# A change to a kernel

A Trainium2 kernel in Tile for eight cores. Each change is traced through the code before it is run; then its result is given, and at the end why.

## The inputs

From the reference program:

~~~python
D_MODEL = 1024
BATCH = 1
SEQ = 1024
DEPTH = 1
GRID_W = 64
N_MEM = 256
BRANCH_W = 256
N_BRANCH = 5
NA_HEADS = 4
NA_HD = 64
NA_KH = 8
NA_KW = 16
DA_HEADS = 4
DA_QK = 32
DA_V = 64
Q_BLOCK = 128
ALIBI_BASE = 8.0
POOL_WINDOWS = (2, 4, 8, 16)
POOL_GROUPS = 4
POOL_GC = 64
SG_CHUNK = 128
SG_GROUPS = 4
SG_GC = 64
MEM_HEADS = 4
MEM_HD = 64
N_SLABS = 15
SLAB_COLS = N_SLABS * BRANCH_W
IN_COLS = SLAB_COLS + N_BRANCH * D_MODEL
EPS = 1e-6
kernel_name = "gated_parallel_hybrid_encoder"
_first_inputs = setup_float32
_narrow_inputs = setup_float32
~~~

The reference program's inputs, by name, type and shape, before any split over the cores:

~~~text
x: bfloat16 [1, 1024, 1024]
mem: bfloat16 [1, 256, 1024]
norm_g: bfloat16 [1, 1024]
w_in: bfloat16 [1, 1024, 8960]
b_gate: bfloat16 [1, 5, 1024]
a_qn_g: bfloat16 [1, 64]
a_kn_g: bfloat16 [1, 64]
a_rpb: bfloat16 [1, 4, 15, 31]
b_qn_g: bfloat16 [1, 32]
b_kn_g: bfloat16 [1, 32]
b_lam_q1: bfloat16 [1, 32]
b_lam_k1: bfloat16 [1, 32]
b_lam_q2: bfloat16 [1, 32]
b_lam_k2: bfloat16 [1, 32]
b_sub_g: bfloat16 [1, 64]
c_w: bfloat16 [1, 4, 64, 64]
c_scale: bfloat16 [1, 256]
d_ln_g: bfloat16 [1, 256]
d_ln_b: bfloat16 [1, 256]
d_ws: bfloat16 [1, 4, 128, 128]
d_bs: bfloat16 [1, 4, 128]
m_norm_g: bfloat16 [1, 1024]
m_wkv: bfloat16 [1, 1024, 512]
m_qn_g: bfloat16 [1, 64]
m_kn_g: bfloat16 [1, 64]
w_branch: bfloat16 [1, 5, 256, 1024]
w_out: bfloat16 [1, 1024, 1024]
~~~

## The kernel

This version passes the check below.

~~~python
import numpy as np
import concourse.bass as bass
from concourse import mybir
from concourse.libnrt import get_dma_mask_from_physical
from concourse.replica_groups import CoreAddress, logical_to_physical_core_id
BF = mybir.dt.bfloat16
F32 = mybir.dt.float32
FH = mybir.dt.float16
A = mybir.AluOpType
AF = mybir.ActivationFunctionType
X = mybir.AxisListType.X
EPS = 1e-6
NEG = -1e30
PAD = 8
U0 = 896
ALIAS = {"wout": "xt", "MK": "xt", "tg": "wS", "acc": "mt", "wBd": "memT"}
SIZE = {"xt": 8192, "wS": 6144, "mt": 2048, "memT": 2048}
def input_shard_spec():
    return {}
def _tables():
    mask = np.full((2, 128, 4, 12, 64), NEG, np.float32)
    for half in range(2):
        for t in range(4):
            for rp in range(2):
                r = 8 * half + 2 * t + rp
                rs = min(max(r - 4, 0), 8)
                for c in range(64):
                    cs = min(max(c - 8, 0), 48)
                    for kr in range(12):
                        if rs <= kr + 4 * half < rs + 8:
                            mask[half, rp * 64 + c, t, kr, cs:cs + 16] = 0.0
    inv = np.zeros((8, 512), np.float32)
    for core in range(8):
        w = 2 << (core >> 1)
        t = np.arange(512) + 512 * (core & 1)
        lo = np.clip(t - w // 2, 0, 1023)
        hi = np.clip(t - w // 2 + w - 1, 0, 1023)
        inv[core] = 1.0 / (hi - lo + 1)
    blk = np.zeros((128, 128), np.float32)
    blk[:64, :64] = 1 / 64
    blk[64:96, 64:96] = 1 / 32
    blk[96:, 96:] = 1 / 32
    blk64 = np.zeros((128, 128), np.float32)
    blk64[:64, :64] = 1 / 64
    blk64[64:, 64:] = 1 / 64
    ident = np.eye(128, dtype=np.float32)
    slopes = np.array([[(2.0 ** (-2.0 * (i // 2 + 1)))] for i in range(8)], np.float32)
    return mask.reshape(2, 128, 3072)[:, ::-1], inv, blk, blk64, ident, slopes
def kernel(tc, ins, outs):
    import ml_dtypes
    nc = tc.nc
    bf = ml_dtypes.bfloat16
    mask, inv, blk, blk64, ident, slopes = _tables()
    t_mask = nc.inline_tensor(mask.astype(bf), name="t_mask")
    t_inv = nc.inline_tensor(inv, name="t_inv")
    t_mats = nc.inline_tensor(np.stack([ident, blk, blk64, ident[::-1]], 1).astype(bf), name="t_mats")
    t_slope = nc.inline_tensor(slopes, name="t_slope")
    scratch = nc.dram_tensor("rpb_pad", [24, 160], BF)
    def rv(eng, expr, lo, hi):
        return nc.s_assert_within(eng.snap(expr), lo, hi, skip_runtime_bounds_check_because="partition id is below 8")
    sp, act, pool_e = nc.sync, nc.scalar, nc.gpsimd
    p_sp = sp.partition_id()
    sp_h = rv(sp, p_sp >> 1, 0, 3)
    sp_half = rv(sp, p_sp & 1, 0, 1)
    pe_c = nc.tensor.partition_id()
    pe_half = rv(nc.tensor, pe_c & 1, 0, 1)
    pe_par = rv(nc.tensor, pe_c >> 2, 0, 1)
    p_dv = nc.vector.partition_id()
    dv_half = rv(nc.vector, p_dv & 1, 0, 1)
    dv_w2 = rv(nc.vector, 1 << (p_dv >> 1), 1, 8)
    x2 = ins["x"][0]
    w2 = ins["w_in"][0]
    ov = outs[0][0]
    from contextlib import ExitStack
    with ExitStack() as es:
        cp = es.enter_context(tc.sbuf_pool(name="cp", bufs=1))
        wk = es.enter_context(tc.sbuf_pool(name="wk", bufs=2))
        pp = es.enter_context(tc.psum_pool(name="pp", bufs=1))
        def psum(tag, shape, dt=F32, bufs=1):
            return pp.tile(shape, dt, name=tag, tag=tag, bufs=bufs)
        def mm():
            return psum("mm", [128, 512], F32, 2)
        def ss(shape=(128, 1024), dt=F32):
            return psum("s", list(shape), dt, 2)
        def tps(dt=BF):
            return psum("tp", [128, 1024], dt, 1)
        shared = {}
        def const(name, shape, dt):
            tag = ALIAS.get(name, name)
            if tag in SIZE:
                t = shared.setdefault(tag, None) or cp.tile([128, SIZE[tag]], BF, name=tag, tag=tag)
                shared[tag] = t
                n = int(np.prod(shape[1:])) * (2 if dt == F32 else 1)
                f = t[:, 0:n]
                f = f if dt == BF else f.bitcast(dt)
                if len(shape) == 3:
                    f = f.rearrange("p (a b) -> p a b", a=shape[1])
                if len(shape) == 4:
                    f = f.rearrange("p (a b c) -> p a b c", a=shape[1], b=shape[2])
                if len(shape) == 5:
                    f = f.rearrange("p (a b c d) -> p a b c d", a=shape[1], b=shape[2], c=shape[3])
                return f
            return cp.tile(shape, dt, name=name, tag=tag)
        mats = const("mats", [128, 4, 128], BF)
        xt = const("xt", [128, 8, 1024], BF)
        xv = x2.rearrange("(a p) n -> p a n", p=128)
        gcol = const("gcol", [128, 2, 8], BF)
        rz = const("rz", [24, 160], BF)
        nhalf = const("nhalf", [128, 8], F32)
        epsc = const("epsc", [128, 1], F32)
        cols = const("cols", [128, 8], BF)
        ht = const("ht", [128, 8, 1024 + 2 * PAD], FH)
        nc.vector.memset(cols[:], 0.0)
        nc.vector.memset(cols[0:64, 4:5], 1.0)
        pool_e.memset(nhalf[:], -0.5)
        pool_e.memset(epsc[:], EPS)
        pool_e.memset(rz[:], 0.0)
        sp.dma_start(out=xt[:, 0], in_=xv[:, 0])
        act.dma_start(out=mats[:], in_=t_mats[:, :, :])
        act.dma_start(out=gcol[:, 0], in_=ins["norm_g"][0].rearrange("(a p) -> p a", p=128))
        sp.dma_start(out=xt[:, 1], in_=xv[:, 1])
        for i in range(2, 8, 2):
            sp.dma_start(out=xt[:, i:i + 2], in_=xv[:, i:i + 2])
        ident_b, blk_b, blk64_b, flip_b = (mats[:, i, :] for i in range(4))
        ident_ht = const("ident_h", [128, 128], FH)
        ident_h = ident_ht[:]
        def col(eng, src, p0, n, j):
            eng.dma_start(out=cols[p0:p0 + n, j:j + 1], in_=src.rearrange("(p o) -> p o", o=1))
        col(pool_e, ins["a_kn_g"][0], 0, 64, 1)
        col(pool_e, ins["b_kn_g"][0], 64, 32, 1)
        col(pool_e, ins["b_kn_g"][0], 96, 32, 1)
        col(pool_e, ins["a_qn_g"][0], 0, 64, 0)
        col(pool_e, ins["b_qn_g"][0], 64, 32, 0)
        col(pool_e, ins["b_qn_g"][0], 96, 32, 0)
        wS = const("wS", [128, 8, 6, 2, 64], BF)
        wv = w2[:, 0:3840].rearrange("(a p) (s c) -> p a s c", p=128, c=256)
        def load_pair(j, s0, step):
            for i in range(2):
                sp.dma_start(out=wS[:, :, j, i], in_=wv[:, :, s0 + step * i, bass.ds(sp_h * 64, 64)])
        def wpair(k, j):
            return wS[:, k, j].rearrange("p a b -> p (a b)")
        load_pair(1, 1, 4)
        load_pair(0, 0, 4)
        load_pair(2, 2, 4)
        mt = const("mt", [128, 2, 1024], BF)
        sp.dma_start(out=mt[:], in_=ins["mem"][0].rearrange("(a p) d -> p a d", p=128))
        wkv = const("wkv", [128, 8, 2, 64], BF)
        for s in range(2):
            sp.dma_start(out=wkv[:, :, s], in_=ins["m_wkv"][0].rearrange("(a p) (s c) -> p a s c", p=128, c=256)[:, :, s, bass.ds(sp_h * 64, 64)])
        load_pair(4, 8, 5)
        colf = const("colf", [128, 8], F32)
        gcf = const("gcf", [128, 2, 8], F32)
        pool_e.memset(ht[:, :, 0:PAD], 0.0)
        pool_e.memset(ht[:, :, 1024 + PAD:], 0.0)
        ssx = const("ssx", [128, 10], F32)
        rx = const("rx", [128, 10], F32)
        def rms_rows(src, j):
            junk = wk.tile([128, 1024], BF, name="junk", tag="junk", bufs=1)
            act.activation(junk[:], src, AF.Square, accum_out=ssx[:, j:j + 1])
            nc.vector.tensor_scalar(ssx[:, j:j + 1], ssx[:, j:j + 1], 1.0 / 1024, EPS, A.mult, A.add)
            pool_e.tensor_tensor(rx[:, j:j + 1], ssx[:, j:j + 1], nhalf[:, 0:1], A.pow)
            nc.vector.tensor_scalar(src.bitcast(FH), src, rx[:, j:j + 1], None, A.mult)
        def scaled_copy(eng, dst, src, sc):
            if eng is act:
                act.activation(dst, src, AF.Copy, scale=sc)
            else:
                nc.vector.tensor_scalar(dst, src, sc, None, A.mult)
        nc.vector.tensor_copy(ident_ht[:], mats[:, 0])
        nc.vector.tensor_copy(gcf[:, 0], gcol[:, 0])
        for g in range(4):
            for i in range(2):
                rms_rows(xt[:, 2 * g + i], 2 * g + i)
            tp = ss((128, 8, 256), FH)
            for i in range(2):
                for k in range(8):
                    nc.tensor.transpose(tp[:, k, 128 * i:128 * i + 128], xt[:, 2 * g + i, 128 * k:128 * k + 128].bitcast(FH), ident_h)
            for k in range(8):
                scaled_copy(act if k == 7 else nc.vector, ht[:, k, PAD + 256 * g:PAD + 256 * g + 256], tp[:, k], gcf[:, 0, k:k + 1])
        own = PAD + pe_half * 512
        nc.vector.tensor_copy(colf[:, 0:2], cols[:, 0:2])
        nc.vector.tensor_scalar(colf[0:64, 0:1], colf[0:64, 0:1], 0.125, None, A.mult)
        nc.vector.tensor_scalar(colf[64:128, 0:1], colf[64:128, 0:1], 32 ** -0.5, None, A.mult)
        def norm_cols(ps, n, gain, out, blkm, lo=0, hi=128):
            sq = wk.tile([128, 512], BF, name="sq", tag="sq")
            act.activation(sq[lo:hi, :n], ps, AF.Square)
            ms = mm()
            nc.tensor.matmul(ms[lo:hi, :n], lhsT=blkm[lo:hi, lo:hi], rhs=sq[lo:hi, :n], start=True, stop=True)
            ln = wk.tile([128, 528], F32, name="ln", tag="f512", bufs=3)
            act.activation(ln[lo:hi, :n], ms[lo:hi, :n], AF.Ln, bias=epsc[lo:hi, 0:1])
            act.activation(ln[lo:hi, :n], ln[lo:hi, :n], AF.Exp, scale=-0.5)
            nc.vector.scalar_tensor_tensor(out, ps, gain, ln[lo:hi, :n], A.mult, A.mult)
        kT = const("kT", [128, 1024], FH)
        qT = const("qT", [128, 512], FH)
        v = const("v", [128, 8, 128], BF)
        def kproj(t):
            ps = mm()
            for k in range(8):
                nc.tensor.matmul(ps[:], lhsT=wpair(k, 1), rhs=ht[:, k, PAD + 512 * t:PAD + 512 * t + 512], start=k == 0, stop=k == 7)
            norm_cols(ps[:], 512, colf[:, 1:2], kT[:, 512 * t:512 * t + 512], blk_b)
        def vproj(t):
            ps = mm()
            for i in range(4):
                for k in range(8):
                    nc.tensor.matmul(ps[:, 128 * i:128 * i + 128], lhsT=ht[:, k, PAD + 128 * (4 * t + i):PAD + 128 * (4 * t + i) + 128], rhs=wpair(k, 2), start=k == 0, stop=k == 7)
            nc.vector.tensor_copy(v[:, 4 * t:4 * t + 4].rearrange("p a b -> p (a b)"), ps[:])
        kproj(0)
        kproj(1)
        ps = mm()
        for k in range(8):
            nc.tensor.matmul(ps[:], lhsT=wpair(k, 0), rhs=ht[:, k, bass.ds(own, 512)], start=k == 0, stop=k == 7)
        norm_cols(ps[:], 512, colf[:, 0:1], qT[:], blk_b)
        vproj(0)
        vproj(1)
        pool_e.dma_start(out=gcol[:, 1], in_=ins["m_norm_g"][0].rearrange("(a p) -> p a", p=128))
        col(pool_e, ins["m_qn_g"][0], 64, 64, 2)
        col(pool_e, ins["m_kn_g"][0], 64, 64, 3)
        col(pool_e, ins["b_sub_g"][0], 64, 64, 4)
        lamb = const("lamb", [128, 4, 32], BF)
        for j, n in enumerate(("b_lam_q1", "b_lam_k1", "b_lam_q2", "b_lam_k2")):
            pool_e.dma_start(out=lamb[:, j], in_=ins[n][0].partition_broadcast(128))
        lng = const("lng", [128, 2, 256], BF)
        pool_e.dma_start(out=lng[:, 0], in_=ins["d_ln_g"][0].partition_broadcast(128))
        pool_e.dma_start(out=lng[:, 1], in_=ins["d_ln_b"][0].partition_broadcast(128))
        bsb = const("bsb", [128, 4], BF)
        pool_e.dma_start(out=bsb[:], in_=ins["d_bs"][0].rearrange("g p -> p g"))
        slp = const("slp", [128, 1], F32)
        sp.dma_start(out=slp[:], in_=t_slope[bass.ds(p_sp, 1), 0].partition_broadcast(128))
        U = const("U", [128, U0 + 1024], F32)
        pool_e.iota(U[:], pattern=[[-1, U0 + 1024]], base=U0, channel_multiplier=1, allow_small_or_imprecise_dtypes=True)
        act.activation(U[:], U[:], AF.Abs, scale=slp[:, 0:1])
        nc.vector.tensor_copy(gcf[:, 1], gcol[:, 1])
        nc.vector.tensor_copy(colf[:, 2:5], cols[:, 2:5])
        nc.vector.tensor_scalar(colf[64:128, 2:3], colf[64:128, 2:3], 0.125, None, A.mult)
        nc.vector.tensor_scalar(colf[64:128, 4:5], colf[64:128, 4:5], 0.8, None, A.mult)
        sp.dma_start(out=scratch[:, :], in_=rz[:])
        sp.dma_start(out=scratch[bass.ds(4 + 4 * sp_half, 15), 48:79], in_=ins["a_rpb"][0][bass.ds(sp_h, 1)].rearrange("o a b -> (o a) b"))
        load_pair(3, 3, 4)
        NB = const("NB", [128, 4, 12, 64], BF)
        MK = const("MK", [128, 3072], BF)
        for t in range(4):
            for rp in range(2):
                src = bass.AP(tensor=scratch[:, :].tensor, offset=(11 - 2 * t - rp) * 160, ap=[[1, 64], [160, 12], [1, 64]])
                sp.dma_start(out=NB[64 - 64 * rp:128 - 64 * rp, t], in_=src)
        sp.dma_start(out=MK[:], in_=t_mask[bass.ds(sp_half, 1)].rearrange("o p f -> (o p) f"))
        NBf = NB[:].rearrange("p a b c -> p (a b c)")
        pool_e.tensor_tensor(NBf, NBf, MK[:], A.add)
        load_pair(5, 9, 5)
        invt = const("invt", [64, 512], F32)
        sp.dma_start(out=invt[:], in_=t_inv[bass.ds(p_sp, 1)].rearrange("o f -> (o f)").partition_broadcast(64))
        cwb = const("cwb", [64, 64], BF)
        sp.dma_start(out=cwb[:], in_=ins["c_w"][0][bass.ds(sp_h, 1)].rearrange("o c e -> (o c) e"))
        sp.dma_start(out=cols[0:64, 5:6], in_=ins["c_scale"][0].rearrange("(h p) -> h p", p=64)[bass.ds(sp_h, 1)].rearrange("o p -> p o"))
        nc.vector.tensor_copy(colf[:, 5:6], cols[:, 5:6])
        wsb = const("wsb", [128, 4, 128], BF)
        sp.dma_start(out=wsb[:], in_=ins["d_ws"][0].rearrange("g p s -> p g s"))
        wD = const("wD", [128, 8, 768], BF)
        wdv = w2[:, 2560:3328].rearrange("(a p) n -> p a n", p=128)
        for i in range(2):
            sp.dma_start(out=wD[:, 4 * i:4 * i + 4], in_=wdv[:, 4 * i:4 * i + 4])
        wG = const("wG", [128, 8, 5, 128], BF)
        gv = w2[:, 3840:8960].rearrange("(a p) (i n) -> p a i n", p=128, n=1024)
        GORD = (2, 4, 3, 0, 1)
        for i in GORD:
            sp.dma_start(out=wG[:, :, i], in_=gv[:, :, i, bass.ds(p_sp * 128, 128)])
        bgb = const("bgb", [128, 5], BF)
        sp.dma_start(out=bgb[:], in_=ins["b_gate"][0].rearrange("i (s n) -> s n i", n=128)[bass.ds(p_sp, 1)].rearrange("o n i -> (o n) i"))
        bgf = const("bgf", [128, 5], F32)
        nc.vector.tensor_scalar(bgf[:], bgb[:], 0.5, None, A.mult)
        wbv = ins["w_branch"][0]
        wBab = const("wBab", [128, 4, 1024], BF)
        wBcm = const("wBcm", [128, 4, 1024], BF)
        for tile_, lo, br in ((wBcm, 0, 2), (wBcm, 64, 4)):
            sp.dma_start(out=tile_[lo:lo + 64], in_=wbv[br].rearrange("(h p) n -> p h n", p=64))
        for tile_, lo, br in ((wBab, 0, 0), (wBab, 64, 1)):
            sp.dma_start(out=tile_[lo:lo + 64], in_=wbv[br].rearrange("(h p) n -> p h n", p=64))
        wout = const("wout", [128, 8, 1024], BF)
        sp.dma_start(out=wout[:], in_=ins["w_out"][0].rearrange("(a p) n -> p a n", p=128))
        xo = const("xo", [128, 2, 512], BF)
        xov = x2.rearrange("(half pc r j) n -> pc half j r n", half=2, pc=2, r=8)
        for pc in range(2):
            for nh in range(2):
                for hf in range(2):
                    src = xov[pc, hf, :, bass.ds(p_sp, 1), 512 * nh:512 * nh + 512].rearrange("j o n -> j (o n)")
                    sp.dma_start(out=xo[64 * nh + 32 * hf:64 * nh + 32 * hf + 32, pc], in_=src)
        lm = const("lm", [128, 8], F32)
        lj = const("lj", [128, 32], F32)
        for j in range(2):
            nc.vector.tensor_tensor_reduce(lj[:], lamb[:, 2 * j], lamb[:, 2 * j + 1], 1.0, 0.0, A.mult, A.add, lm[:, j:j + 1])
        act.activation(lm[:, 2:4], lm[:, 0:2], AF.Exp)
        nc.vector.tensor_tensor(lm[:, 4:5], lm[:, 3:4], lm[:, 2:3], A.subtract)
        nc.vector.tensor_scalar(lm[:, 4:5], lm[:, 4:5], 0.2, None, A.subtract)
        memT = const("memT", [128, 8, 256], FH)
        for i in range(2):
            rms_rows(mt[:, i], 8 + i)
        for kq in range(2):
            tp = tps(FH)
            tpv = tp[:].rearrange("p (k n) -> p k n", n=256)
            for k in range(4):
                for i in range(2):
                    kk = 4 * kq + k
                    nc.tensor.transpose(tpv[:, k, 128 * i:128 * i + 128], mt[:, i, 128 * kk:128 * kk + 128].bitcast(FH), ident_h)
            for k in range(4):
                kk = 4 * kq + k
                scaled_copy(nc.vector if k % 2 else act, memT[:, kk], tpv[:, k], gcf[:, 1, kk:kk + 1])
        mkT = const("mkT", [128, 256], FH)
        ps = mm()
        for k in range(8):
            nc.tensor.matmul(ps[64:128, 0:256], lhsT=wkv[:, k, 0], rhs=memT[:, k], start=k == 0, stop=k == 7)
        norm_cols(ps[64:128, 0:256], 256, colf[64:128, 3:4], mkT[64:128, :], blk64_b, 64, 128)
        mv = const("mv", [128, 2, 64], BF)
        ps = mm()
        for i in range(2):
            for k in range(8):
                nc.tensor.matmul(ps[:, 64 * i:64 * i + 64], lhsT=memT[:, k, 128 * i:128 * i + 128], rhs=wkv[:, k, 1], start=k == 0, stop=k == 7)
        nc.vector.tensor_copy(mv[:].rearrange("p a b -> p (a b)"), ps[:, 0:128])
        wBd = const("wBd", [128, 2, 1024], BF)
        sp.dma_start(out=wBd[:], in_=wbv[3].rearrange("(h p) n -> p h n", p=128))
        mqT = const("mqT", [128, 512], FH)
        cxs = const("cxs", [64, 528], F32)
        cs = const("cs", [64, 530], F32)
        ones = const("ones", [64, 528], BF)
        pool_e.memset(ones[:], 1.0)
        pool_e.memset(cs[:, 0:1], 0.0)
        p5 = ss()
        for g in range(2):
            for k in range(8):
                nc.tensor.matmul(p5[:, 512 * g:512 * g + 264], lhsT=wpair(k, 4), rhs=ht[:, k, bass.ds(pe_half * 512 + 264 * g, 264)], start=k == 0, stop=k == 7)
        p5v = p5[:].rearrange("p (g n) -> p g n", g=2)
        act.activation(cxs[:].rearrange("p (g n) -> p g n", g=2), p5v[0:64, :, 0:264], AF.Copy)
        mqs = wk.tile([128, 528], F32, name="mqs", tag="f512", bufs=3)
        nc.vector.tensor_copy(mqs[64:128].rearrange("p (g n) -> p g n", g=2), p5v[64:128, :, 0:264])
        norm_cols(mqs[64:128, 8:520], 512, colf[64:128, 2:3], mqT[64:128, :], blk64_b, 64, 128)
        RG = [list(range(8))]
        yab = [const(f"yab{i}", [128, 256], BF) for i in range(2)]
        yab_all = [const(f"yab_all{i}", [128, 8, 32], BF) for i in range(2)]
        ycm = [const(f"ycm{i}", [128, 256], BF) for i in range(2)]
        ycm_all = [const(f"ycm_all{i}", [128, 8, 32], BF) for i in range(2)]
        yd8 = const("yd8", [128, 8, 64], BF)
        yd_all = const("yd_all", [128, 8, 64], BF)
        tg_ = const("tg", [128, 4, 8, 192], BF)
        tg = [tg_[:, 0], tg_[:, 1], tg_[:, 2, :, 0:128], tg_[:, 3, :, 0:128]]
        g_all = [const(f"g_all{i}", [128, 8, 192 if i < 2 else 128], BF) for i in range(4)]
        oc = [const(f"oc{i}", [128, 512], BF) for i in range(2)]
        og = const("og", [128, 2, 8, 512], BF)
        dsts = [t[:] for t in (*yab_all, *ycm_all, yd_all, *g_all, og)]
        cc = es.enter_context(tc.collective(replica_groups=RG, shared_outs=dsts, sems=11))
        def a2a(sem, dst, src):
            cc.remote_dma_broadcast_einops(dst, src, remote_sem=cc.sems[sem], rearrange="R p S f -> S p R f")
            cc.wait_inc(cc.sems[sem], 16, acquire=[dst])
        GSET = ((2, 4, 3), (0, 1))
        htp = [ht[:, k, PAD:PAD + 1024].rearrange("p (f c q) -> p c f q", f=2, c=2) for k in range(8)]
        def gates(st, pc):
            buf = tg[2 * st + pc].rearrange("p s (i f j) -> p i f s j", f=2, j=32)
            for n, i in enumerate(GSET[st]):
                ps = mm()
                for k in range(8):
                    nc.tensor.matmul(ps[:].rearrange("p (f q) -> p f q", f=2), lhsT=wG[:, k, i], rhs=htp[k][:, pc], start=k == 0, stop=k == 7)
                act.activation(buf[:, n], ps[:].rearrange("p (f s j) -> p f s j", f=2, s=8), AF.Tanh, bias=bgf[:, i:i + 1], scale=0.5)
        def send_gates(st, pc):
            a2a(5 + 2 * st + pc, g_all[2 * st + pc][:], tg[2 * st + pc])
        def gview(i, pc):
            st = 0 if i in GSET[0] else 1
            n = GSET[st].index(i)
            return g_all[2 * st + pc][:, :, 64 * n:64 * n + 64]
        def zgate(pair, name):
            ps = mm()
            for k in range(8):
                nc.tensor.matmul(ps[:], lhsT=wpair(k, pair), rhs=ht[:, k, bass.ds(own, 512)], start=k == 0, stop=k == 7)
            th = wk.tile([128, 528], F32, name="th", tag="f512", bufs=3)
            act.activation(th[:, :512], ps[:], AF.Tanh, scale=0.5)
            gz = const(name, [128, 512], BF)
            nc.vector.scalar_tensor_tensor(gz[:], th[:, :512], 1.0, ps[:], A.add, A.mult)
            return gz
        def dbranch():
            uvp = ss()
            for k in range(8):
                nc.tensor.matmul(uvp[:, 0:512], lhsT=ht[:, k, bass.ds(PAD + pe_c * 128, 128)], rhs=wD[:, k, 0:512], start=k == 0, stop=k == 7)
            for k in range(8):
                nc.tensor.matmul(uvp[:, 512:768], lhsT=ht[:, k, bass.ds(PAD + pe_c * 128, 128)], rhs=wD[:, k, 512:768], start=k == 0, stop=k == 7)
            duv = const("duv", [128, 512], F32)
            act.activation(duv[:], uvp[:, 0:512], AF.Gelu_apprx_tanh)
            du, dv = duv[:, 0:256], duv[:, 256:512]
            dz = const("dz", [128, 256], F32)
            act.activation(dz[:], uvp[:, 512:768], AF.Tanh, scale=0.5)
            nc.vector.scalar_tensor_tensor(dz[:], dz[:], 1.0, uvp[:, 512:768], A.add, A.mult)
            st = const("st", [128, 6], F32)
            ag = const("agst", [128, 2], F32)
            rstd = const("rstd", [128, 1], F32)
            nc.vector.bn_stats(st[:], dv)
            nc.vector.bn_aggr(ag[:], st[:])
            nc.vector.tensor_scalar(ag[:, 1:2], ag[:, 1:2], EPS, None, A.add)
            pool_e.tensor_tensor(rstd[:], ag[:, 1:2], nhalf[:, 0:1], A.pow)
            nc.vector.tensor_scalar(dv, dv, ag[:, 0:1], rstd[:, 0:1], A.subtract, A.mult)
            pool_e.tensor_tensor(dv, dv, lng[:, 0], A.mult)
            vn = const("vn", [128, 256], BF)
            pool_e.tensor_tensor(vn[:], dv, lng[:, 1], A.add)
            wsT = const("wsT", [128, 4, 128], BF)
            tp = tps()
            for g in range(4):
                nc.tensor.transpose(tp[:, 128 * g:128 * g + 128], wsb[:, g], ident_b)
            nc.vector.tensor_copy(wsT[:].rearrange("p a b -> p (a b)"), tp[:, 0:512])
            mx_ = mm()
            for g in range(4):
                nc.tensor.matmul(mx_[:, 64 * g:64 * g + 64], lhsT=wsT[:, g], rhs=vn[:, 64 * g:64 * g + 64], start=True, stop=True)
            bsf = const("bsf", [128, 4], F32)
            nc.vector.tensor_copy(bsf[:], bsb[:])
            for g in range(4):
                nc.vector.scalar_tensor_tensor(du[:, 64 * g:64 * g + 64], mx_[:, 64 * g:64 * g + 64], bsf[:, g:g + 1], du[:, 64 * g:64 * g + 64], A.add, A.mult)
            yd = const("yd", [128, 256], BF)
            nc.vector.tensor_tensor(yd[:], du, dz[:], A.mult)
            tp = tps()
            for j in range(2):
                nc.tensor.transpose(tp[:, 128 * j:128 * j + 128], yd[:, 128 * j:128 * j + 128], ident_b)
            for rep in range(2):
                nc.vector.tensor_copy(yd8[:, 4 * rep:4 * rep + 4].rearrange("p s (a j) -> p a s j", a=2), tp[:, 0:256].rearrange("p (a s j) -> p a s j", a=2, s=4))
        def cbranch(gz_cm):
            nc.vector.tensor_tensor_scan(cs[:, 1:529], ones[:], cxs[:], 0.0, A.mult, A.add)
            dl = const("dl", [64, 512], F32)
            nc.vector.tensor_tensor(dl[:], cs[:, bass.ds(dv_w2 + PAD, 512)], cs[:, bass.ds(PAD - dv_w2, 512)], A.subtract)
            pool_e.tensor_tensor(dl[:], dl[:], invt[:], A.mult)
            dlb = const("dlb", [64, 512], BF)
            pool_e.tensor_tensor(dlb[:], dl[:], cxs[:, 8:520], A.subtract)
            ps = mm()
            nc.tensor.matmul(ps[0:64, :], lhsT=cwb[:], rhs=dlb[:], start=True, stop=True)
            for c in range(2):
                sl = slice(256 * c, 256 * c + 256)
                nc.vector.scalar_tensor_tensor(ycm[c][0:64], ps[0:64, sl], colf[0:64, 5:6], gz_cm[0:64, sl], A.mult, A.mult)
        def mattn(gz_cm):
            sm = ss()
            for t in range(4):
                nc.tensor.matmul(sm[:, 256 * t:256 * t + 256], lhsT=mqT[64:128, 128 * t:128 * t + 128], rhs=mkT[64:128, :], start=True, stop=True)
            mst = const("mst", [128, 3, 4], F32)
            nc.vector.tensor_reduce(mst[:, 0], sm[:].rearrange("p (t k) -> p t k", t=4), X, A.max, negate=True)
            pm = wk.tile([128, 1024], BF, name="P", tag="P", bufs=4)
            for t in range(4):
                act.activation(pm[:, 256 * t:256 * t + 256], sm[:, 256 * t:256 * t + 256], AF.Exp, bias=mst[:, 0, t:t + 1], accum_out=mst[:, 1, t:t + 1])
            nc.vector.reciprocal(mst[:, 2], mst[:, 1])
            for t in range(4):
                nc.vector.tensor_scalar(pm[:, 256 * t:256 * t + 256], pm[:, 256 * t:256 * t + 256], mst[:, 2, t:t + 1], None, A.mult)
            tp = tps()
            tpv = tp[:].rearrange("p (j q) -> p j q", j=2)
            for t in range(4):
                for j in range(2):
                    nc.tensor.transpose(tpv[:, j, 128 * t:128 * t + 128], pm[:, 256 * t + 128 * j:256 * t + 128 * j + 128], ident_b)
            pmT = wk.tile([128, 2, 512], BF, name="pT", tag="pT")
            act.activation(pmT[:].rearrange("p a b -> p (a b)"), tp[:], AF.Copy)
            o = mm()
            for j in range(2):
                nc.tensor.matmul(o[64:128, :], lhsT=mv[:, j], rhs=pmT[:, j], start=j == 0, stop=j == 1)
            for c in range(2):
                sl = slice(256 * c, 256 * c + 256)
                nc.vector.tensor_tensor(ycm[c][64:128], o[64:128, sl], gz_cm[64:128, sl], A.mult)
        SPAN = ((0, 5), (0, 6), (0, 6), (1, 6))
        nst = const("nst", [128, 4, 4], F32)
        def opsum():
            return psum("o", [128, 64], F32, 1)
        osb = [const(f"osb{t}", [128, 128], BF) for t in range(4)]
        def na_tile(t):
            j0, j1 = SPAN[t]
            n = 128 * (j1 - j0)
            s = ss()
            nbv = NB[:, t].rearrange("p a b -> p (a b)")
            for a0 in range(0, n, 512):
                a1 = min(n, a0 + 512)
                nc.tensor.matmul(s[:, a0:a1], lhsT=flip_b, rhs=nbv[:, 128 * j0 + a0:128 * j0 + a1], start=True, stop=False)
                nc.tensor.matmul(s[:, a0:a1], lhsT=qT[0:64, 128 * t:128 * t + 128], rhs=kT[0:64, bass.ds(pe_half * 256 + 128 * j0 + a0, a1 - a0)], start=False, stop=True)
            nc.vector.tensor_reduce(nst[:, t, 1:2], s[:, :n], X, A.max, negate=True)
            p = wk.tile([128, 1024], BF, name="P", tag="P", bufs=4)
            act.activation(p[:, :n], s[:, :n], AF.Exp, bias=nst[:, t, 1:2], accum_out=nst[:, t, 2:3])
            nc.vector.reciprocal(nst[:, t, 3:4], nst[:, t, 2:3])
            tp = tps()
            for j in range(j1 - j0):
                nc.tensor.transpose(tp[:, 128 * j:128 * j + 128], p[:, 128 * j:128 * j + 128], ident_b)
            pT = wk.tile([128, 1024], BF, name="pT", tag="pT")
            act.activation(pT[:, :n], tp[:, :n], AF.Copy)
            o = opsum()
            for j in range(j0, j1):
                nc.tensor.matmul(o[:], lhsT=pT[:, 128 * (j - j0):128 * (j - j0) + 128], rhs=v[:, bass.ds(pe_half * 2 + j, 1), 0:64].rearrange("p o e -> p (o e)"), start=j == j0, stop=j == j1 - 1)
            nc.vector.tensor_scalar(osb[t][:, 0:64], o[:], nst[:, t, 3:4], None, A.mult)
        dst = const("dst", [128, 4, 16], F32)
        def da_tile(t, gz_ab):
            st = dst[:, t]
            P, S2 = [], []
            for m in range(2):
                S2.append(ss())
            for a in range(2):
                for m in range(2):
                    lo = 64 + 32 * m
                    nc.tensor.matmul(S2[m][:, 512 * a:512 * a + 512], lhsT=qT[lo:lo + 32, 128 * t:128 * t + 128], rhs=kT[lo:lo + 32, 512 * a:512 * a + 512], start=True, stop=True, tile_position=(lo, 0))
            for m in (1, 0):
                sb = wk.tile([128, 1024], F32, name="sb", tag="sb")
                off = U0 - 128 * t - dv_half * 512
                nc.vector.tensor_tensor_reduce(sb[:], S2[m][:], U[:, bass.ds(off, 1024)], 1.0, -3e38, A.subtract, A.max, st[:, m:m + 1])
                nc.vector.tensor_scalar(st[:, 2 + m:3 + m], st[:, m:m + 1], -1.0, None, A.mult)
                p = wk.tile([128, 1024], BF, name="P", tag="P", bufs=4)
                act.activation(p[:], sb[:], AF.Exp, bias=st[:, 2 + m:3 + m], accum_out=st[:, 4 + m:5 + m])
                P.insert(0, p)
            nc.vector.reciprocal(st[:, 6:8], st[:, 4:6])
            nc.vector.scalar_tensor_tensor(st[:, 8:9], st[:, 4:5], lm[:, 4:5], st[:, 7:8], A.mult, A.mult)
            nc.vector.tensor_scalar(P[1][:], P[1][:], st[:, 8:9], None, A.mult)
            nc.vector.tensor_tensor(P[0][:], P[0][:], P[1][:], A.add)
            tp = tps()
            for j in range(8):
                nc.tensor.transpose(tp[:, 128 * j:128 * j + 128], P[0][:, 128 * j:128 * j + 128], ident_b)
            pT = wk.tile([128, 1024], BF, name="pT", tag="pT")
            act.activation(pT[:], tp[:], AF.Copy)
            o = opsum()
            for j in range(8):
                nc.tensor.matmul(o[:], lhsT=pT[:, 128 * j:128 * j + 128], rhs=v[:, j, 64:128], start=j == 0, stop=j == 7)
            ob = wk.tile([128, 64], F32, name="ob", tag="ob")
            oj = wk.tile([128, 64], F32, name="oj", tag="oj")
            nc.vector.tensor_scalar(ob[:], o[:], st[:, 6:7], None, A.mult)
            nc.vector.tensor_tensor_reduce(oj[:], ob[:], ob[:], 1.0, 0.0, A.mult, A.add, st[:, 9:10])
            nc.vector.tensor_scalar(st[:, 9:10], st[:, 9:10], 1.0 / 64, EPS, A.mult, A.add)
            pool_e.tensor_tensor(st[:, 10:11], st[:, 9:10], nhalf[:, 0:1], A.pow)
            nc.vector.tensor_scalar(osb[t][:, 64:128], ob[:], st[:, 10:11], None, A.mult)
            tp = tps()
            nc.tensor.transpose(tp[:, 0:128], osb[t][:], ident_b)
            pc, q = t // 2, t % 2
            nc.vector.scalar_tensor_tensor(yab[pc][:, 128 * q:128 * q + 128], tp[:, 0:128], colf[:, 4:5], gz_ab[:, 128 * t:128 * t + 128], A.mult, A.mult)
        def ab_piece(pc, gz_ab):
            for t in (2 * pc, 2 * pc + 1):
                na_tile(t)
                da_tile(t, gz_ab)
        def send(sem, dst, src):
            a2a(sem, dst[:], src[:].rearrange("p (s j) -> p s j", s=8))
        acc_ = const("acc", [128, 2, 8, 64], F32)
        def cmd_branches(pc):
            acc = acc_[:, pc]
            pc_, pm_ = mm(), mm()
            yv = ycm_all[pc][:].rearrange("p (h f) j -> p h f j", f=2)
            for n in range(8):
                for h in range(4):
                    for p_, lo in ((pc_, 0), (pm_, 64)):
                        nc.tensor.matmul(p_[:, 64 * n:64 * n + 64], lhsT=wBcm[lo:lo + 64, h, 128 * n:128 * n + 128], rhs=yv[lo:lo + 64, h], start=h == 0, stop=h == 3)
            def nv(t):
                return t[:].rearrange("p (n q) -> p n q", n=8)
            nc.vector.scalar_tensor_tensor(acc, gview(2, pc), 1.0, nv(pc_), A.add, A.mult)
            tm = wk.tile([128, 8, 64], F32, name="tm", tag="f512", bufs=3)
            nc.vector.scalar_tensor_tensor(tm[:], gview(4, pc), 1.0, nv(pm_), A.add, A.mult)
            pool_e.tensor_tensor(acc, acc, tm[:], A.add)
            pd_ = mm()
            ydv = yd_all[:].rearrange("p (f c b) (a j) -> p b c f a j", f=2, c=2, a=2)
            for n in range(8):
                for j in range(2):
                    rhs = ydv[:, bass.ds(pe_par, 1), pc, :, j].rearrange("p o f j -> p (o f) j")
                    nc.tensor.matmul(pd_[:, 64 * n:64 * n + 64].rearrange("p (f j) -> p f j", f=2), lhsT=wBd[:, j, 128 * n:128 * n + 128], rhs=rhs, start=j == 0, stop=j == 1)
            tm = wk.tile([128, 8, 64], F32, name="tm", tag="f512", bufs=3)
            nc.vector.scalar_tensor_tensor(tm[:], gview(3, pc), 1.0, nv(pd_), A.add, A.mult)
            pool_e.tensor_tensor(acc, acc, tm[:], A.add)
        mg = [const(f"mg{i}", [128, 8, 64], BF) for i in range(2)]
        def tail(pc):
            pa, pb = mm(), mm()
            yv = yab_all[pc][:].rearrange("p (h f) j -> p h f j", f=2)
            for n in range(8):
                for h in range(4):
                    for p_, lo in ((pa, 0), (pb, 64)):
                        nc.tensor.matmul(p_[:, 64 * n:64 * n + 64], lhsT=wBab[lo:lo + 64, h, 128 * n:128 * n + 128], rhs=yv[lo:lo + 64, h], start=h == 0, stop=h == 3)
            t1 = wk.tile([128, 8, 64], F32, name="t1", tag="f512", bufs=3)
            t2 = wk.tile([128, 8, 64], F32, name="t2", tag="f512", bufs=3)
            for n in range(0, 8, 4):
                sl = slice(n, n + 4)
                for tt, gi, p_ in ((t1, 0, pa), (t2, 1, pb)):
                    nc.vector.scalar_tensor_tensor(tt[:, sl], gview(gi, pc)[:, sl], 1.0, p_[:, 64 * n:64 * n + 256].rearrange("p (n q) -> p n q", n=4), A.add, A.mult)
                nc.vector.tensor_tensor(t1[:, sl], t1[:, sl], acc_[:, pc, sl], A.add)
                nc.vector.tensor_tensor(mg[pc][:, sl], t1[:, sl], t2[:, sl], A.add)
            ps = mm()
            for k in range(8):
                for nh in range(2):
                    nc.tensor.matmul(ps[64 * nh:64 * nh + 64, :], lhsT=mg[pc][:, k], rhs=wout[:, k, 512 * nh:512 * nh + 512], start=k == 0, stop=k == 7)
            nc.vector.scalar_tensor_tensor(oc[pc][:], ps[:], 0.25, xo[:, pc], A.mult, A.add)
            sem = cc.sems[9 + pc]
            for arm in tc.SwitchCoreId([mybir.EngineType.Pool], n=128):
                rk = arm.logical % 8
                root = logical_to_physical_core_id(arm.logical - rk, 0)
                masks = [get_dma_mask_from_physical(logical_to_physical_core_id(arm.logical - rk + r, 0), root) for r in range(8)]
                to = CoreAddress.from_physical(root)
                cc.remote_dma(og[:, pc, rk], oc[pc][:], remote_sem=sem, pid=to.pnc, routing_id=to.rid, dma_engine_mask=masks[rk])
                if rk == 0:
                    cc.wait_inc(sem, sum(bin(m).count("1") for m in masks), acquire=[og[:, pc]])
            oview = ov.rearrange("(f c r j) n -> c f j r n", f=2, c=2, r=8)
            with tc.If(p_sp == 0):
                for nh in range(2):
                    for hf in range(2):
                        sp.dma_start(out=oview[pc, hf, :, :, 512 * nh:512 * nh + 512], in_=og[64 * nh + 32 * hf:64 * nh + 32 * hf + 32, pc])
        gz_ab = zgate(3, "gz_ab")
        gz_cm = zgate(5, "gz_cm")
        dbranch()
        a2a(0, yd_all[:], yd8[:])
        mattn(gz_cm)
        cbranch(gz_cm)
        for pc in range(2):
            send(1 + pc, ycm_all[pc], ycm[pc])
        with tc.high_priority(offset=400):
            ab_piece(0, gz_ab)
        for st in range(2):
            gates(st, 0)
            send_gates(st, 0)
        send(3, yab_all[0], yab[0])
        cmd_branches(0)
        with tc.high_priority(offset=100):
            ab_piece(1, gz_ab)
        gates(0, 1)
        send_gates(0, 1)
        tail(0)
        gates(1, 1)
        send_gates(1, 1)
        cmd_branches(1)
        send(4, yab_all[1], yab[1])
        tail(1)
~~~

## The check

Each version is built for the chip and then run in the instruction-level simulator with its race detector on. The run must end, and the outputs must be finite and agree with the reference within bounds. A version can fail by a data race, a semaphore race, a deadlock, NaN or inf, wrong values, a read of memory that it has not written, or a refusal by the build. The simulator fills memory that was never written with NaN and refuses most reads of bytes that still belong to an earlier tile. Tile gives a tile its slot at its first write; tiles of one tag take their slots in the order in which the code first writes them, while other ready work may be reordered; a deadlock over slots is found when the kernel is built.

## Change 1, to the kernel above

~~~diff
--- before.py
+++ after.py
@@ -149,91 +149,101 @@
             sp.dma_start(out=wkv[:, :, s], in_=ins["m_wkv"][0].rearrange("(a p) (s c) -> p a s c", p=128, c=256)[:, :, s, bass.ds(sp_h * 64, 64)])
         load_pair(4, 8, 5)
         colf = const("colf", [128, 8], F32)
-        gcf = const("gcf", [128, 2, 8], F32)
         pool_e.memset(ht[:, :, 0:PAD], 0.0)
         pool_e.memset(ht[:, :, 1024 + PAD:], 0.0)
         ssx = const("ssx", [128, 10], F32)
         rx = const("rx", [128, 10], F32)
+        last = {}
         def rms_rows(src, j):
             junk = wk.tile([128, 1024], BF, name="junk", tag="junk", bufs=1)
             act.activation(junk[:], src, AF.Square, accum_out=ssx[:, j:j + 1])
             nc.vector.tensor_scalar(ssx[:, j:j + 1], ssx[:, j:j + 1], 1.0 / 1024, EPS, A.mult, A.add)
-            pool_e.tensor_tensor(rx[:, j:j + 1], ssx[:, j:j + 1], nhalf[:, 0:1], A.pow)
+            last["pool"] = pool_e.tensor_tensor(rx[:, j:j + 1], ssx[:, j:j + 1], nhalf[:, 0:1], A.pow)
             nc.vector.tensor_scalar(src.bitcast(FH), src, rx[:, j:j + 1], None, A.mult)
-        def scaled_copy(eng, dst, src, sc):
-            if eng is act:
-                act.activation(dst, src, AF.Copy, scale=sc)
-            else:
-                nc.vector.tensor_scalar(dst, src, sc, None, A.mult)
+        gx = const("gx", [128, 8, 128], BF)
         nc.vector.tensor_copy(ident_ht[:], mats[:, 0])
-        nc.vector.tensor_copy(gcf[:, 0], gcol[:, 0])
-        for g in range(4):
-            for i in range(2):
-                rms_rows(xt[:, 2 * g + i], 2 * g + i)
-            tp = ss((128, 8, 256), FH)
-            for i in range(2):
-                for k in range(8):
-                    nc.tensor.transpose(tp[:, k, 128 * i:128 * i + 128], xt[:, 2 * g + i, 128 * k:128 * k + 128].bitcast(FH), ident_h)
-            for k in range(8):
-                scaled_copy(act if k == 7 else nc.vector, ht[:, k, PAD + 256 * g:PAD + 256 * g + 256], tp[:, k], gcf[:, 0, k:k + 1])
+        nc.vector.tensor_copy(gx[:], gcol[:, 0].unsqueeze(2).broadcast_to([128, 8, 128]))
+        def t_psum(n):
+            return psum("tp" if n % 3 == 0 else "s", [128, 8, 128], FH, 1 if n % 3 == 0 else 2)
+        for n in range(8):
+            rms_rows(xt[:, n], n)
+            tp = t_psum(n)
+            for k in range(8):
+                nc.tensor.transpose(tp[:, k], xt[:, n, 128 * k:128 * k + 128].bitcast(FH), ident_h)
+            last["dve"] = nc.vector.tensor_tensor(ht[:, :, PAD + 128 * n:PAD + 128 * n + 128], tp[:], gx[:], A.mult)
         own = PAD + pe_half * 512
-        nc.vector.tensor_copy(colf[:, 0:2], cols[:, 0:2])
-        nc.vector.tensor_scalar(colf[0:64, 0:1], colf[0:64, 0:1], 0.125, None, A.mult)
-        nc.vector.tensor_scalar(colf[64:128, 0:1], colf[64:128, 0:1], 32 ** -0.5, None, A.mult)
-        def norm_cols(ps, n, gain, out, blkm, lo=0, hi=128):
-            sq = wk.tile([128, 512], BF, name="sq", tag="sq")
-            act.activation(sq[lo:hi, :n], ps, AF.Square)
-            ms = mm()
-            nc.tensor.matmul(ms[lo:hi, :n], lhsT=blkm[lo:hi, lo:hi], rhs=sq[lo:hi, :n], start=True, stop=True)
-            ln = wk.tile([128, 528], F32, name="ln", tag="f512", bufs=3)
-            act.activation(ln[lo:hi, :n], ms[lo:hi, :n], AF.Ln, bias=epsc[lo:hi, 0:1])
-            act.activation(ln[lo:hi, :n], ln[lo:hi, :n], AF.Exp, scale=-0.5)
-            nc.vector.scalar_tensor_tensor(out, ps, gain, ln[lo:hi, :n], A.mult, A.mult)
+        def queue_after(*names):
+            st = ExitStack()
+            for n in names:
+                st.enter_context(tc.issue_after(last[n].ins))
+            return st
+        with queue_after("pool", "dve"):
+            pool_e.dma_start(out=gcol[:, 1], in_=ins["m_norm_g"][0].rearrange("(a p) -> p a", p=128))
+            col(pool_e, ins["m_qn_g"][0], 64, 64, 2)
+            col(pool_e, ins["m_kn_g"][0], 64, 64, 3)
+            col(pool_e, ins["b_sub_g"][0], 64, 64, 4)
+            lamb = const("lamb", [128, 4, 32], BF)
+            for j, n in enumerate(("b_lam_q1", "b_lam_k1", "b_lam_q2", "b_lam_k2")):
+                pool_e.dma_start(out=lamb[:, j], in_=ins[n][0].partition_broadcast(128))
+            lng = const("lng", [128, 2, 256], BF)
+            pool_e.dma_start(out=lng[:, 0], in_=ins["d_ln_g"][0].partition_broadcast(128))
+            pool_e.dma_start(out=lng[:, 1], in_=ins["d_ln_b"][0].partition_broadcast(128))
+            bsb = const("bsb", [128, 4], BF)
+            pool_e.dma_start(out=bsb[:], in_=ins["d_bs"][0].rearrange("g p -> p g"))
+            slp = const("slp", [128, 1], F32)
+            sp.dma_start(out=slp[:], in_=t_slope[bass.ds(p_sp, 1), 0].partition_broadcast(128))
+            U = const("U", [128, U0 + 1024], F32)
+            pool_e.iota(U[:], pattern=[[-1, U0 + 1024]], base=U0, channel_multiplier=1, allow_small_or_imprecise_dtypes=True)
+            act.activation(U[:], U[:], AF.Abs, scale=slp[:, 0:1])
+            nc.vector.tensor_copy(gx[:], gcol[:, 1].unsqueeze(2).broadcast_to([128, 8, 128]))
+            nc.vector.tensor_copy(colf[:, 0:2], cols[:, 0:2])
+            nc.vector.tensor_scalar(colf[0:64, 0:1], colf[0:64, 0:1], 0.125, None, A.mult)
+            nc.vector.tensor_scalar(colf[64:128, 0:1], colf[64:128, 0:1], 32 ** -0.5, None, A.mult)
+            nc.vector.tensor_copy(colf[:, 2:5], cols[:, 2:5])
+            nc.vector.tensor_scalar(colf[64:128, 2:3], colf[64:128, 2:3], 0.125, None, A.mult)
+            nc.vector.tensor_scalar(colf[64:128, 4:5], colf[64:128, 4:5], 0.8, None, A.mult)
+            sp.dma_start(out=scratch[:, :], in_=rz[:])
+            sp.dma_start(out=scratch[bass.ds(4 + 4 * sp_half, 15), 48:79], in_=ins["a_rpb"][0][bass.ds(sp_h, 1)].rearrange("o a b -> (o a) b"))
         kT = const("kT", [128, 1024], FH)
         qT = const("qT", [128, 512], FH)
         v = const("v", [128, 8, 128], BF)
-        def kproj(t):
-            ps = mm()
-            for k in range(8):
-                nc.tensor.matmul(ps[:], lhsT=wpair(k, 1), rhs=ht[:, k, PAD + 512 * t:PAD + 512 * t + 512], start=k == 0, stop=k == 7)
-            norm_cols(ps[:], 512, colf[:, 1:2], kT[:, 512 * t:512 * t + 512], blk_b)
+        kp, qp = ss(), psum("o", [128, 512], F32, 1)
+        for t in range(2):
+            for k in range(8):
+                nc.tensor.matmul(kp[:, 512 * t:512 * t + 512], lhsT=wpair(k, 1), rhs=ht[:, k, PAD + 512 * t:PAD + 512 * t + 512], start=k == 0, stop=k == 7)
+        for k in range(8):
+            nc.tensor.matmul(qp[:], lhsT=wpair(k, 0), rhs=ht[:, k, bass.ds(own, 512)], start=k == 0, stop=k == 7)
         def vproj(t):
             ps = mm()
             for i in range(4):
                 for k in range(8):
                     nc.tensor.matmul(ps[:, 128 * i:128 * i + 128], lhsT=ht[:, k, PAD + 128 * (4 * t + i):PAD + 128 * (4 * t + i) + 128], rhs=wpair(k, 2), start=k == 0, stop=k == 7)
             nc.vector.tensor_copy(v[:, 4 * t:4 * t + 4].rearrange("p a b -> p (a b)"), ps[:])
-        kproj(0)
-        kproj(1)
-        ps = mm()
-        for k in range(8):
-            nc.tensor.matmul(ps[:], lhsT=wpair(k, 0), rhs=ht[:, k, bass.ds(own, 512)], start=k == 0, stop=k == 7)
-        norm_cols(ps[:], 512, colf[:, 0:1], qT[:], blk_b)
+        def sq_of(ps, n, lo=0, hi=128, blkm=None):
+            sq = wk.tile([128, 512], BF, name="sq", tag="sq")
+            act.activation(sq[lo:hi, :n], ps, AF.Square)
+            return sq
+        ks = ss()
+        for t in range(2):
+            sq = sq_of(kp[:, 512 * t:512 * t + 512], 512)
+            nc.tensor.matmul(ks[:, 512 * t:512 * t + 512], lhsT=blk_b, rhs=sq[:], start=True, stop=True)
+        sq = sq_of(qp[:], 512)
+        qs = psum("tp", [128, 512], F32, 1)
+        nc.tensor.matmul(qs[:], lhsT=blk_b, rhs=sq[:], start=True, stop=True)
+        def rsqrt_batch(work):
+            rs = [wk.tile([128, 1024], F32, name="sb", tag="sb") for _ in work]
+            for r, (src, lo, hi, n) in zip(rs, work):
+                act.activation(r[lo:hi, :n], src, AF.Ln, bias=epsc[lo:hi, 0:1])
+            for r, (src, lo, hi, n) in zip(rs, work):
+                act.activation(r[lo:hi, :n], r[lo:hi, :n], AF.Exp, scale=-0.5)
+            return rs
+        rk, rq = rsqrt_batch(((ks[:], 0, 128, 1024), (qs[:], 0, 128, 512)))
+        for t in range(2):
+            sl = slice(512 * t, 512 * t + 512)
+            nc.vector.scalar_tensor_tensor(kT[:, sl], kp[:, sl], colf[:, 1:2], rk[:, sl], A.mult, A.mult)
+        nc.vector.scalar_tensor_tensor(qT[:], qp[:], colf[:, 0:1], rq[:, :512], A.mult, A.mult)
         vproj(0)
         vproj(1)
-        pool_e.dma_start(out=gcol[:, 1], in_=ins["m_norm_g"][0].rearrange("(a p) -> p a", p=128))
-        col(pool_e, ins["m_qn_g"][0], 64, 64, 2)
-        col(pool_e, ins["m_kn_g"][0], 64, 64, 3)
-        col(pool_e, ins["b_sub_g"][0], 64, 64, 4)
-        lamb = const("lamb", [128, 4, 32], BF)
-        for j, n in enumerate(("b_lam_q1", "b_lam_k1", "b_lam_q2", "b_lam_k2")):
-            pool_e.dma_start(out=lamb[:, j], in_=ins[n][0].partition_broadcast(128))
-        lng = const("lng", [128, 2, 256], BF)
-        pool_e.dma_start(out=lng[:, 0], in_=ins["d_ln_g"][0].partition_broadcast(128))
-        pool_e.dma_start(out=lng[:, 1], in_=ins["d_ln_b"][0].partition_broadcast(128))
-        bsb = const("bsb", [128, 4], BF)
-        pool_e.dma_start(out=bsb[:], in_=ins["d_bs"][0].rearrange("g p -> p g"))
-        slp = const("slp", [128, 1], F32)
-        sp.dma_start(out=slp[:], in_=t_slope[bass.ds(p_sp, 1), 0].partition_broadcast(128))
-        U = const("U", [128, U0 + 1024], F32)
-        pool_e.iota(U[:], pattern=[[-1, U0 + 1024]], base=U0, channel_multiplier=1, allow_small_or_imprecise_dtypes=True)
-        act.activation(U[:], U[:], AF.Abs, scale=slp[:, 0:1])
-        nc.vector.tensor_copy(gcf[:, 1], gcol[:, 1])
-        nc.vector.tensor_copy(colf[:, 2:5], cols[:, 2:5])
-        nc.vector.tensor_scalar(colf[64:128, 2:3], colf[64:128, 2:3], 0.125, None, A.mult)
-        nc.vector.tensor_scalar(colf[64:128, 4:5], colf[64:128, 4:5], 0.8, None, A.mult)
-        sp.dma_start(out=scratch[:, :], in_=rz[:])
-        sp.dma_start(out=scratch[bass.ds(4 + 4 * sp_half, 15), 48:79], in_=ins["a_rpb"][0][bass.ds(sp_h, 1)].rearrange("o a b -> (o a) b"))
         load_pair(3, 3, 4)
         NB = const("NB", [128, 4, 12, 64], BF)
         MK = const("MK", [128, 3072], BF)
@@ -289,32 +299,6 @@
         act.activation(lm[:, 2:4], lm[:, 0:2], AF.Exp)
         nc.vector.tensor_tensor(lm[:, 4:5], lm[:, 3:4], lm[:, 2:3], A.subtract)
         nc.vector.tensor_scalar(lm[:, 4:5], lm[:, 4:5], 0.2, None, A.subtract)
-        memT = const("memT", [128, 8, 256], FH)
-        for i in range(2):
-            rms_rows(mt[:, i], 8 + i)
-        for kq in range(2):
-            tp = tps(FH)
-            tpv = tp[:].rearrange("p (k n) -> p k n", n=256)
-            for k in range(4):
-                for i in range(2):
-                    kk = 4 * kq + k
-                    nc.tensor.transpose(tpv[:, k, 128 * i:128 * i + 128], mt[:, i, 128 * kk:128 * kk + 128].bitcast(FH), ident_h)
-            for k in range(4):
-                kk = 4 * kq + k
-                scaled_copy(nc.vector if k % 2 else act, memT[:, kk], tpv[:, k], gcf[:, 1, kk:kk + 1])
-        mkT = const("mkT", [128, 256], FH)
-        ps = mm()
-        for k in range(8):
-            nc.tensor.matmul(ps[64:128, 0:256], lhsT=wkv[:, k, 0], rhs=memT[:, k], start=k == 0, stop=k == 7)
-        norm_cols(ps[64:128, 0:256], 256, colf[64:128, 3:4], mkT[64:128, :], blk64_b, 64, 128)
-        mv = const("mv", [128, 2, 64], BF)
-        ps = mm()
-        for i in range(2):
-            for k in range(8):
-                nc.tensor.matmul(ps[:, 64 * i:64 * i + 64], lhsT=memT[:, k, 128 * i:128 * i + 128], rhs=wkv[:, k, 1], start=k == 0, stop=k == 7)
-        nc.vector.tensor_copy(mv[:].rearrange("p a b -> p (a b)"), ps[:, 0:128])
-        wBd = const("wBd", [128, 2, 1024], BF)
-        sp.dma_start(out=wBd[:], in_=wbv[3].rearrange("(h p) n -> p h n", p=128))
         mqT = const("mqT", [128, 512], FH)
         cxs = const("cxs", [64, 528], F32)
         cs = const("cs", [64, 530], F32)
@@ -329,7 +313,37 @@
         act.activation(cxs[:].rearrange("p (g n) -> p g n", g=2), p5v[0:64, :, 0:264], AF.Copy)
         mqs = wk.tile([128, 528], F32, name="mqs", tag="f512", bufs=3)
         nc.vector.tensor_copy(mqs[64:128].rearrange("p (g n) -> p g n", g=2), p5v[64:128, :, 0:264])
-        norm_cols(mqs[64:128, 8:520], 512, colf[64:128, 2:3], mqT[64:128, :], blk64_b, 64, 128)
+        memT = const("memT", [128, 8, 256], FH)
+        for i in range(2):
+            rms_rows(mt[:, i], 8 + i)
+        for i in range(2):
+            tp = psum("tp", [128, 8, 128], FH, 1)
+            for k in range(8):
+                nc.tensor.transpose(tp[:, k], mt[:, i, 128 * k:128 * k + 128].bitcast(FH), ident_h)
+            nc.vector.tensor_tensor(memT[:, :, 128 * i:128 * i + 128], tp[:], gx[:], A.mult)
+        mkT = const("mkT", [128, 256], FH)
+        mkp = mm()
+        for k in range(8):
+            nc.tensor.matmul(mkp[64:128, 0:256], lhsT=wkv[:, k, 0], rhs=memT[:, k], start=k == 0, stop=k == 7)
+        mks_ = const("mks_", [128, 256], F32)
+        nc.vector.tensor_copy(mks_[64:128], mkp[64:128, 0:256])
+        sq = sq_of(mks_[64:128], 256, 64, 128)
+        mqs2 = psum("o", [128, 512], F32, 1)
+        nc.tensor.matmul(mqs2[64:128, 0:256], lhsT=blk64_b[64:128, 64:128], rhs=sq[64:128, :256], start=True, stop=True)
+        mv = const("mv", [128, 2, 64], BF)
+        ps = mm()
+        for i in range(2):
+            for k in range(8):
+                nc.tensor.matmul(ps[:, 64 * i:64 * i + 64], lhsT=memT[:, k, 128 * i:128 * i + 128], rhs=wkv[:, k, 1], start=k == 0, stop=k == 7)
+        nc.vector.tensor_copy(mv[:].rearrange("p a b -> p (a b)"), ps[:, 0:128])
+        sq = sq_of(mqs[64:128, 8:520], 512, 64, 128)
+        mqm = psum("tp", [128, 512], F32, 1)
+        nc.tensor.matmul(mqm[64:128, :], lhsT=blk64_b[64:128, 64:128], rhs=sq[64:128, :], start=True, stop=True)
+        rq, rk = rsqrt_batch(((mqm[64:128, :], 64, 128, 512), (mqs2[64:128, 0:256], 64, 128, 256)))
+        nc.vector.scalar_tensor_tensor(mqT[64:128, :], mqs[64:128, 8:520], colf[64:128, 2:3], rq[64:128, :512], A.mult, A.mult)
+        nc.vector.scalar_tensor_tensor(mkT[64:128, :], mks_[64:128], colf[64:128, 3:4], rk[64:128, :256], A.mult, A.mult)
+        wBd = const("wBd", [128, 2, 1024], BF)
+        sp.dma_start(out=wBd[:], in_=wbv[3].rearrange("(h p) n -> p h n", p=128))
         RG = [list(range(8))]
         yab = [const(f"yab{i}", [128, 256], BF) for i in range(2)]
         yab_all = [const(f"yab_all{i}", [128, 8, 32], BF) for i in range(2)]
~~~

### Trace

1. Hunks in order.
- Setup: `gcf` goes; `last`, `gx` [128,8,128] BF and `t_psum` come in. `rms_rows` records its Pool instruction.
- x phase: eight passes of one row tile replace four of two. They use PSUM tags `tp` and `s`, and one DVE multiply evacuates each pass.
- A `queue_after` block takes the gain loads, `lamb`, `lng`, `bsb`, `slp`, `U`, the `gx` rewrite, `colf` and the scratch DMAs.
- k/q: `kp` and `ks` on tag `s`, `qp` on `o`, `qs` on `tp`, and `rsqrt_batch` on tag `sb`. `norm_cols` and `scaled_copy` are deleted.
- The memory phase moves below `p5`, with new `mks_`, `mqs2` on `o` and `mqm` on `tp`.

2. Do the PSUM tags still fit? `mm` is 2 x 2 KiB, 2 banks. `s` is 2 x 4 KiB, 4 banks. `o` grows from 256 B to 2048 B but was padded to a bank already, 1 bank. The sum is 8 of 8.

3. SBUF grows by `gx` 2048 and `mks_` 1024, less `gcf` 64. The total has to be added in bytes per partition, rounded to 32.
- mats 1024, xt 16384, gcol/rz/nhalf/epsc/cols 448, ht 16640, ident_h 256, wS 12288, mt 4096, wkv 2048, colf 32, ssx+rx 128: 53344.
- kT/qT/v 5120, lamb/lng/bsb/slp 1344, U 7680, NB 6144, invt 2048, cwb 128, wsb 1024: 76832.
- wD 12288, wG 10240, bgb+bgf 64, wBab+wBcm 16384, xo 2048, lm+lj 160: 118016.
- memT 4096, mkT+mv 768, mqT 1024, cxs 2112, cs 2144, ones 1056: 129216.
- yab, yab_all, ycm, ycm_all, yd8, yd_all 6144, g_all 10240, oc 2048, og 16384, gz 2048: 166080.
- duv 2048, dz 1024, st/agst/rstd 96, vn 512, wsT 1024, bsf 32, yd 512, dl 2048, dlb 1024, mst+nst 128, osb 1024, dst 256, mg 2048: 177856.
- wk: junk 2048, sq 2048, f512 6336, P 8192, pT 4096, sb 8192, ob+oj 1024, together 31936: 209792.
- gx and mks_ 3072: 212864.
The Trainium skill's SBUF page gives 224 - 16 = 208 KiB usable, which is 212992. It fits with 128 bytes spare, a thin margin but on the right side. `rsqrt_batch` borrows tag `sb` at its existing size [128,1024] F32, so it adds nothing.

4. Slots in the x phase: n=0 takes tp, 1 and 2 take s, 3 tp, 4 and 5 s, 6 tp, 7 s. The s tile of n=4 waits for the DVE read of n=1, and tp of n=3 for that of n=0. The last pass is n=7. Then `kp` takes an s slot after n=5's read, and `ks` the other after n=7's. `kp` needs all of `ht`, whose writer for n=7 does not need `kp`. No cycle.

5. Are the x operands legal? `tp[:, k]` is a 256-byte run, so eight fill one bank. The transpose is fp16 into an FH tile with even aligned runs, the case where each element lands at its own address by the PSUM page of the Trainium skill. `tensor_tensor(ht[...], tp[:], gx[:])` has one PSUM input and one SBUF input, so the two-PSUM rule is not hit. Shapes are all [128,8,128]. Columns run from PAD+0 to PAD+1023; the pads come from the Pool memsets. The `gx` gain is `gcol[:, 0]` in bf16, exact against the old fp32 copy.

6. Could the rewrite of `gx` from `gcol[:, 1]` overtake the eight multiplies? It is traced after them, so write-after-read is tracked, and `issue_after(last["dve"].ins)` also puts it behind n=7 on DVE. Its reader, the `memT` multiply, is traced later. The order is right.

7. Does `queue_after("pool","dve")` close a cycle? Edges go from row 7's `pow` and multiply to later instructions on the same engine. Nothing up to row 7 needs `lamb`, `U`, gains 2 to 4 or `gcol[:, 1]`. The `gx` rewrite waits for a Pool DMA that waits only for the `pow`. ACT's `Abs` waits for the iota and `slp`; row 7's Square does not depend on it. The edges all point forward.

8. `colf[:, 0:2]` is copied from `cols`, filled by the early `col` calls, before the `kp` evacuation reads `colf[:, 1:2]`. The scale factors remain once each: 0.125 and 32 ** -0.5 on column 0, 0.125 on column 2 and 0.8 on column 4. None is doubled.

9. k/q. `kp[:, 0:512]` and `kp[:, 512:1024]` are separate banks, so each `start` clears only its own. Three `sq` tiles go through two slots; the third waits for the first `ks` matmul, which waits only for `sq` and `ks`. `qs` takes `tp` after row 6. Ln over `ks[:]` reads 1024 written columns and over `qs[:]` 512. Exp is in place on written ranges. `rk` serves kT with slices 0:512 and 512:1024, `rq[:, :512]` serves qT. `scalar_tensor_tensor` has PSUM in0 and SBUF in1. The formula is unchanged.

10. `p5` follows on tag `s`; it needs one of the two slots, and `ks`'s is freed first, by the Ln. `mqs` holds one of three f512 slots until mqT, and no f512 tile lies between, since the norms now use `sb`. That closes the f512 question.

11. Memory phase. Two `tp` tiles fill `memT[:, :, 0:128]` and `[128:256]`, all 256 columns, before the matmuls. `mkp[64:128, 0:256]` is copied to `mks_[64:128]`, so the later reads touch written partitions only. `mqs2` takes `o` after the qT write frees `qp`. `mqm` takes `tp` after the second memT multiply. The tuples are (mqm, 512) then (mqs2, 256), unpacked as `rq, rk`: sources and lengths match. Both `sb` slots are free once kT and qT are written. Both SBUF inputs of each final multiply start at partition 64, one quadrant, so no hang pair arises.

12. Aliases. `wBd` shares `memT` and its DMA still follows both memT readers. `acc` shares `mt`, whose transposes remain earlier. `MK` and `wout` share `xt`, read last by row 7's transposes. `mt` is written by its DMA before the moved `rms_rows`. No deleted name is left: `norm_cols`, `scaled_copy` and `gcf` have no remaining caller. Inside `tail`, `rk` is local.

13. Weighing. No fault is found. The thinnest place is SBUF space, 212864 of 212992. The riskiest new access is the reuse of `gx` for the second gain, closed by tracked order and by `with queue_after("pool", "dve")`. The forecast is that the version builds and agrees with the reference.

Verdict before the run: it passes the check (chance of passing: 80 in 100).

### Result

The version was refused by the build.

~~~text
ValueError: Not enough space for pool "wk" with 31.1875 kb per partition, max_allocated=0 in MemoryType.SB. There was 31.15625 kb per partition left
Pool allocated at kernel.py:88
~~~

## Trying a fix

The message says that pool `wk` needs 31.1875 KiB, or 31936 bytes, and finds 31.15625 KiB, or 31904: 32 bytes short. The recount of `wk` gives 31936. The printed `cp` tiles add up to 180928, so 160 of the assumed 212992 bytes are not available; which allocation or limit takes them is not printed. Before the change `cp` held 177920 bytes; `gx` adds 2048 and `mks_` 1024, and dropping `gcf` returns 64. That growth of 3008 uses up the room. A repair must free at least 32 bytes. `mks_` lives only from its PSUM copy to the final `mkT` multiply, so it needs no permanent space. Tag `f512` already has three 2112-byte slots, and only `mqs` holds one there. Its 1024 bytes can move there, which leaves the batching intact.

~~~diff
--- before.py
+++ after.py
@@ -326,5 +326,5 @@
         for k in range(8):
             nc.tensor.matmul(mkp[64:128, 0:256], lhsT=wkv[:, k, 0], rhs=memT[:, k], start=k == 0, stop=k == 7)
-        mks_ = const("mks_", [128, 256], F32)
+        mks_ = wk.tile([128, 256], F32, name="mks_", tag="f512", bufs=3)
         nc.vector.tensor_copy(mks_[64:128], mkp[64:128, 0:256])
         sq = sq_of(mks_[64:128], 256, 64, 128)
~~~

`cp` falls by 1024 bytes and `wk` stays at 31936, so the space left becomes 32928, 992 above the need. In `f512`, `mqs` and `mks_` hold two slots, the first `th` takes the third, and the second `th` waits for the `mqT` multiply, which needs neither gate. No cycle follows. All reads of `mks_` cover written partitions. The remaining risk is a fault of the large change that the allocation error hid, such as in its `queue_after` edges. Chance of passing: 84 in 100.

The patched version passed the check.

The run confirms that the shortage is gone and that the patched version agrees with the reference; it was not run on a chip. The patch cures the fault: `cp` demands 1024 bytes less and the change stays whole. It gives up one of the three `f512` slots until the `mkT` multiply, so the second `th` may have to wait for a slot. `dz`, also 1024 bytes and short-lived, shows another place, not run.

## Why change 1 failed

The rule that decides is the allocator's: each pool must fit in what the pools before it leave. `bufs=1` tiles of `cp` with a tag of their own take their bytes for the whole kernel, however short their use. `wk` takes, per tag, its slots times the largest tile.

Before the change these lines were protected only by the room left over: by the printed tiles, 3136 bytes under 212992, less the 160 bytes that no printed line explains. That was 2976, and the net growth of `cp` was 3008.

On a chip. The build refuses this version, so no program exists and nothing reaches a chip.

The trace in hindsight. Step 3 went wrong in its conclusion, not in its sum. It took the SBUF page's usable size, which the page marks as approximate, as an exact limit, and the printed tiles as everything that occupies SBUF. The bytes missing from that count were more than the 128 it had to spare.

Step 13 named space as the thinnest place, yet called the `gx` reuse the riskiest access and left the chance at 80. A margin of four 32-byte units deserved to be treated as open. Its "No fault is found" and its forecast that the version builds were false for that reason. The patched version, which differs only in where `mks_` lies, builds and agrees with the reference.

To carry over. When a change adds `bufs=1` tiles to a nearly full SBUF, sum both pools in padded bytes and treat a spare of a hundred-odd bytes under the approximate 208 KiB as unproven, since here the builder had 160 bytes less than the assumed 212992.
